# A change to a kernel

A Trainium2 kernel in raw Bass. Each change is traced through the code before it is run; then its result is given, and at the end why.

## The inputs

From the reference program:

~~~python
D_MODEL = 1024
BATCH = 1
SEQ = 256
DEPTH = 2
N_MIXERS = 2
PLE_DIM = 256
FFN_HIDDEN = ((8 * D_MODEL // 3 + 255) // 256) * 256
DA_HEADS = 8
DA_HEAD_DIM = D_MODEL // (2 * DA_HEADS)
Q_BLOCK = 128
NA_HEADS = 16
NA_HEAD_DIM = D_MODEL // NA_HEADS
GRID_W = 64
NA_KR = 8
NA_KC = 16
NORM_EPS = 1e-6
SUBLN_EPS = 1e-5
N_HEADS = 16
HEAD_DIM = D_MODEL // N_HEADS
HD = N_HEADS * HEAD_DIM
D_FF = ((8 * D_MODEL + 3 * 256 - 1) // (3 * 256)) * 256
BLOCK_Q = 128
N_A = DEPTH // 2
N_B = DEPTH - N_A
EPS = 1e-6
_drawn_inputs = setup_inputs
def setup_inputs(seed=0):
    out = dict(first_inputs(seed))
    for name, value in second_inputs(seed + 1).items():
        if name != "x":
            out[name + "_2"] = value
    return out
def setup_inputs(seed=0):
    import zlib
    import numpy as np
    out = dict(_drawn_inputs(seed))
    spreads = {}
    factors = {'norm_ple': 5.791,
     'da_lambda_k1': 8.0,
     'da_lambda_q2': 8.0,
     'na_b_qkv': 3.836,
     'attn_norm_g_2': 2.789,
     'shared_norm_g_2': 3.397,
     'shared_b_f_2': 5.372,
     'shared_k_norm_g_2': 8.0,
     'fox_q_norm_g_2': 8.0,
     'ple_norm_g_2': 8.0}
    for name, (base, spread) in spreads.items():
        noise = np.random.default_rng([zlib.crc32(name.encode()), seed]).standard_normal(out[name].shape)
        drawn = base * np.exp(spread * noise) if base else spread * noise
        out[name] = __import__('jax').numpy.asarray(drawn.astype(out[name].dtype))
    for name, factor in factors.items():
        out[name] = (out[name] * factor).astype(out[name].dtype)
    return out
~~~

## The kernel

This version passes the check below. Parts that the changes do not touch are left out, as marked.

~~~python
from contextlib import ExitStack
import math
import concourse.bass as bass
from concourse import mybir
F32 = mybir.dt.float32
F32R = mybir.dt.float32r
BF16 = mybir.dt.bfloat16
ALU = mybir.AluOpType
ACT = mybir.ActivationFunctionType
AX_X = mybir.AxisListType.X
P = 128
S = 256
T = S // P
D = 1024
KB = D // P
F = 2816
GC_COLS = 256
NG = F // GC_COLS
PD = 256
HG = 4
L_DA, L_NA, L_SB, L_FX = range(4)
LAYERS = 4
SCALE = 0.125
LAM_INIT = 0.8 - 0.6 * math.exp(-0.3 * 0)
MASKED = -1e30
RPB_ROW = 64
EPS = 1e-6
SUB_EPS = 1e-5
RING = 6
AHEAD = RING - 2
X_AT = {0: (0,), 2: (1, 2, 3)}
def splits(u):
    return u + 1 + min(u + 1, 2)
def landed(u):
    return 32 * (u // RING + (u % RING > 1))
LO_AHEAD = AHEAD - 1
U_QKV = 0
QK_UNITS, V_UNITS = KB // 2, KB // 4
GROUP_UNITS = QK_UNITS + V_UNITS
U_WO = U_QKV + HG * GROUP_UNITS
SIDE_SLOT = U_WO + 6
GAIN_SLOT = 14
U_GU0 = U_WO + KB
U_FFN = U_GU0 + 4
U_DOWN_LAST = U_FFN + 6 * (NG - 1)
U_PROJ = U_DOWN_LAST + 2
U_GATE = U_PROJ + 2
UNITS = U_GATE + KB
G_WO, G_DOWN, G_GATE, GROUPS = 4, 5, 6, 7
def outs(b, L, g):
    if b < 2:
        return GROUPS * L + g
    return (GROUPS - HG // 2) * L + (g // 2 if g < G_WO else g - HG // 2)
def count(labels):
    return {x: n + 1 for n, x in enumerate(labels)}
PE_STEPS = {
    L_DA: [["evacqk"], ["turnqk"], ["scores0"], ["scores1"], [], ["turnp0"], ["pv0", "turnp1"], ["pv1*"], ["turno*"]],
    L_NA: [["evacqk"], ["turnqk"], ["scores0"], ["scores1"], [], ["turnp0"], ["turnp1"], ["pvt*"]],
    L_SB: [["evacqk"], ["turnqk"], ["scores0"], ["scores1"], [], ["turnp0"], ["turnp1"], ["pvt*"]],
    L_FX: [["evacqk"], [], ["turnqk"], ["scores0"], ["scores1"], ["turnp0"], ["turnp1"], ["pvt*"]],
}
ACT_STEPS = {
    L_DA: [["evacqk"], ["turnqk"], [], ["exp0"], ["exp1"], ["turnp0"], ["pv0", "turnp1"], ["pv1*"], ["turno*"]],
    L_NA: [["evacqk"], ["turnqk"], [], ["exp0"], ["exp1"], ["turnp0"], ["turnp1"], ["pvt*"]],
    L_SB: [["evacqk"], ["turnqk"], [], ["exp0"], ["exp1"], ["turnp0"], ["turnp1"], ["pvt*"]],
    L_FX: [["evacqk"], [], ["turnqk"], [], ["exp0", "exp1+"], ["turnp0"], ["turnp1"], ["pvt*"]],
}
DVE_STEPS = {
    L_DA: [[], ["turnqk"], ["evacv", "scores0"], ["scores1"], ["post0"], ["post1"], ["pv0", "turnp1"], ["pv1*"],
           ["turno*"]],
    L_NA: [["evacqk"], ["turnqk"], ["evacv", "scores0"], ["scores1"], ["post0"], ["turnp0", "post1"], ["turnp1"],
           ["pvt*"]],
    L_SB: [[], [], ["evacv", "scores0"], ["scores1"], ["post0", "post1"], ["turnp0"], ["turnp1"], ["pvt*"]],
    L_FX: [["evacqk"], ["headnorm"], ["evacv"], ["mask", "scores0"], ["scores1", "post0"], ["turnp0", "post1"], ["turnp1"],
           ["pvt*"]],
}
V_WAITS = {L_DA: {"pv0": 8, "pv1": 9, "turno": 10}, L_NA: {"pvt": 8}, L_SB: {"pvt": 8}, L_FX: {"pvt": 8}}
def steps(tables, L, s, behind=False):
    found = []
    for j in range(HG)[::-1]:
        r = s - GROUP_UNITS * j - QK_UNITS
        if L == L_FX and j == 0 and r > 0:
            r = r if r == 1 else r - 1 if r > 2 else -1
        if 0 <= r < len(tables[L]) + 2:
            names = tables[L][r] if r < len(tables[L]) else []
            if j % 2 == 0 or L == L_FX and j < HG - 1:
                names = [x for x in names if x.rstrip("+*") not in V_WAITS[L]]
                names = names + [x + "+" for x in V_WAITS[L] if V_WAITS[L][x] == r]
            for name in names:
                late = name.endswith("+") or name.endswith("*") and j < HG - 1
                if late == behind:
                    found.append((name.rstrip("+*"), j))
    return found
def keys(L, t):
    return P if L >= L_SB and t == 0 else S
def split_scores(L):
    return L < L_SB
def p_blocks(L, t):
    n = keys(L, t) // P
    if L == L_DA:
        return [(0, b, k) for b in range(2) for k in range(n)]
    return [(q, b, k) for q in range(2) for b in range(2) for k in range(n)]
FORGET = {2: "flog", 3: "flogB", 5: "flogT", 6: "fcum"}
def halves_at(r):
    return (2 * r, 2 * r + 1)
def turn_events():
    ev = []
    for L in range(LAYERS):
        for s in range(UNITS):
# ... lines 110 to 112 left out
                if s in (first, first + 1):
                    ev += [("x", L, n, q) for q in halves_at(s - first)]
            if s == GAIN_SLOT and L == 0:
                ev.append(("gain", 1))
            if L == L_FX and s in FORGET:
                ev.append((FORGET[s], L))
            for name, j in steps(PE_STEPS, L, s) + steps(PE_STEPS, L, s, True):
                if name == "turnqk":
                    ev += [("qk", L, j, t) for t in range(T)]
                elif name.startswith("turnp"):
                    t = int(name[-1])
                    ev += [("p", L, j, t, n) for n in range(len(p_blocks(L, t)) // 4)]
                elif name in ("pv0", "pv1"):
                    ev.append(("pv", L, j, int(name[-1])))
                elif name in ("turno", "pvt"):
# ... lines 128 to 135 left out
EV_LIST = turn_events()
EV = {x: n for n, x in enumerate(EV_LIST)}
SPLIT = count([x for x in EV_LIST if x[0] in ("x", "o", "g", "side") or x[0] == "qk" and split_scores(x[1])])
NORMS = [(L, n) for L in range(2) for n in range(3)] + [(1, 3)] + [(L, n) for L in range(2, 4) for n in range(3)]
NORM = count(NORMS)
SUMS = {x: n for n, x in enumerate(NORMS)}
ATT = count([(L, j, t) for L in range(LAYERS) for j in range(HG) for t in range(T)])
SOFT = count([(L, j, t) for L in (L_DA, L_NA, L_FX) for j in range(HG) for t in range(T)])
GAIN_MIX, GAIN_FFN, GAIN_PLE = [0, 8, 48, 56], [16, 24, 64, 72], [32, 40, 80, 88]
GAIN_SHARED, GAIN_SUB, GAIN_K, GAIN_Q, GAIN_FINAL, GAIN_ROWS = 96, 104, 105, 106, 107, 115
def halves(q):
    return q // 2, q % 2
# ... lines 148 to 168 left out
def build(nc, a, out):
    ctx = ExitStack()
    with ctx:
        def sb(name, shape, dt=F32):
            return ctx.enter_context(nc.sbuf_tensor(name, shape, dt))
        def ps(name, shape):
            return ctx.enter_context(nc.psum_tensor(name, shape, F32))
        def sem(name):
            return ctx.enter_context(nc.semaphore(name))
# ... lines 178 to 183 left out
        ohi = sb("ohi", [P, KB, S], F32R)
        olo = sb("olo", [P, KB, S], F32R)
# ... lines 186 to 235 left out
        rpb_dram = nc.dram_tensor("rpb_scratch", (120, 2, RPB_ROW), F32, kind="Internal").ap()
        nfc_dram = nc.dram_tensor("nfc_scratch", (16, S), F32, kind="Internal").ap()
# ... lines 238 to 273 left out
        out_stored = sem("out_stored")
        def acc_wait(eng, L, g, b, last):
            jobs = HG + HG // 2
            if g < HG:
                done, own = g + (g + b // 2) // 2 + 1, b % 2 == 0
            else:
                done, own = jobs + 3 * (g - HG) + b + 1, b < 3
            if own:
                eng.wait_ge(acc_done, (jobs + 3 * (GROUPS - HG)) * L + done)
            else:
                eng.wait_ge(unit_done, UNITS * L + last + 1)
        def wait_out(eng, e):
            eng.wait_ge(turn_out[e % 2], e // 2 + 1)
        def rs(L, n, t):
            i = NORM[(L, n)] - 1
            return rstd[:, i, t:t + 1]
# ... lines 290 to 292 left out
        def gate_up(L):
            if L < 2:
                return a["ffn_w_gate"][L], a["ffn_w_up"][L], 0
            return a["ffn_w_gu_2"][L - 2], a["ffn_w_gu_2"][L - 2], F
# ... lines 297 to 303 left out
            def load(u, parts, turns=0):
                if not isinstance(turns, int) or u >= RING:
                    sp.wait_ge(lo_done, turns * 6 + splits(u - RING))
                for dst, src, n in parts:
                    sp.dma_start(dst, src).then_inc(weights_in[u % RING], 16 * n)
            def rows(w, kb, c0, c1):
                return w[kb * P:(kb + 1) * P, c0:c1]
            def gain_vector(name, r, n):
                sp.dma_start(gain_rows[r:r + n, :], a[name].rearrange("l (k p) -> (l k) p", p=P)).then_inc(gains_in, 16)
# ... lines 313 to 344 left out
            def gu_parts(L, u, b, c0):
                gate, up, at = gate_up(L)
                dst = raw[:, u % RING, :].rearrange("p (k s c) -> p s k c", k=2, s=2)
                parts = []
                for sx, (w, off) in enumerate(((gate, 0), (up, at))):
                    src = w[2 * b * P:(2 * b + 2) * P, bass.ds(c0 + off, GC_COLS)]
                    parts.append((dst[:, sx], src.rearrange("(k p) c -> p k c", p=P), 1))
                return parts
# ... lines 353 to 392 left out
                def proj_parts(u, half):
                    dst = raw[:, u % RING, :].rearrange("p (k c) -> p k c", k=2)
                    return [(dst, proj_w[L][:, half * 512:half * 512 + 512].rearrange("(k p) c -> p k c", p=P), 2)]
# ... lines 396 to 411 left out
        def _(pool):
            links = [0]
            def link(ins):
                links[0] += 1
                ins.then_inc(pool_link, 1)
                pool.wait_ge(pool_link, links[0])
# ... lines 418 to 421 left out
            for t in range(T):
                pool.iota(dist[:, t, :], pattern=[[-1, S]], base=t * P, channel_multiplier=1,
                          allow_small_or_imprecise_dtypes=True).then_inc(iota_ready, 1)
            def alibi(j):
                pool.wait_ge(dist_ready, T)
                for blk in range(2):
                    slope = 2.0 ** -(2 * j + blk + 1)
                    for t in range(T):
                        for par in range(2):
                            at = par * 512 + blk * 256
                            last = pool.tensor_scalar(bias[:, t, j, at:at + S], dist[:, t, :], -slope, 1.0 / SCALE,
                                                      ALU.mult, ALU.mult)
                last.then_inc(bias_ready, 1)
            def rms(dst, src, n, width, eps, ready):
                link(pool.tensor_scalar(dst, src, 1.0 / width, eps, ALU.mult, ALU.add))
                pool.tensor_tensor(dst, dst, powm[:, 0:n], ALU.pow).then_inc(ready, 1)
            def norm(L, n):
                i = NORM[(L, n)] - 1
                pool.wait_ge(ss_ready, 2 * (SUMS[(L, n)] + 1))
                if (L, n) == (2, 0):
                    for t in range(T):
                        link(pool.tensor_scalar(rstd[:, i, t:t + 1], ss[:, i, t:t + 1], 1.0 / D, v2[:, t:t + 1],
                                                ALU.mult, ALU.add))
                    pool.tensor_tensor(rstd[:, i, :], rstd[:, i, :], powm[:, 0:2], ALU.pow).then_inc(rstd_ready, 1)
                    return
                rms(rstd[:, i, :], ss[:, i, :], 2, D, EPS, rstd_ready)
                if (L, n) == (1, 3):
                    link(pool.tensor_scalar(v2[:, :], ss[:, i, :], EPS / D, EPS * EPS, ALU.mult, ALU.add))
            def load_side(L):
                if L:
                    pool.wait_ge(turned, EV[("side", L - 1)] + 1)
                pool.dma_start(side[:, :, :], side_x[L].rearrange("(t p) c -> p t c", p=P)).then_inc(side_in, 16)
            def head_rms(j):
                if j == 0:
                    link(pool.tensor_scalar(eps_h[:, :], ss[:, NORM[(L_FX, 0)] - 1, :], EPS / D, EPS * EPS,
                                            ALU.mult, ALU.add))
                for t in range(T):
                    pool.wait_ge(sh_ready, 2 * j + t + 1)
                    link(pool.tensor_scalar(r_h[:, t, :], ss_h[:, t, :], 1.0 / 64, eps_h[:, t:t + 1], ALU.mult,
                                            ALU.add))
                    pool.tensor_tensor(r_h[:, t, :], r_h[:, t, :], powm[:, 0:8], ALU.pow).then_inc(rh_ready, 1)
            def forget_load(j):
                pool.dma_start(bias[:, 1, j, :], nfc_dram[4 * j:4 * j + 4, :].rearrange("h (a c) -> a (h c)", a=1)
                               .to_broadcast([P, 4 * S])).then_inc(nfc_load[j], 16)
            def load_nab(j):
                src = a["na_b_qkv"].rearrange("a (s c) -> a s c", s=3)[:, :, j * 256:j * 256 + 256]
                pool.dma_start(nab[:, j % 2, :].rearrange("p (s c) -> p s c", s=3),
                               src.to_broadcast([P, 3, 256])).then_inc(nab_in[j % 2], 16)
# ... lines 470 to 490 left out
            def rpb_gather(t, r2, j):
                for par in range(2):
                    src = bass.AP(tensor=rpb_dram.tensor,
                                  offset=((4 * j + par) * 15 + 7 - 2 * t - r2) * RPB_ROW + 15 - 63,
                                  ap=[[1, 64], [2 * 15 * RPB_ROW, 2], [1, 256]])
                    dst = bias[64 * r2:64 * r2 + 64, t, j, par * 512:par * 512 + 512]
                    pool.dma_start(dst.rearrange("p (x c) -> p x c", x=2), src).then_inc(rpb_in, 16)
            def rpb_window(t, j):
                for par in range(2):
                    b = bias[:, t, j, par * 512:par * 512 + 512].rearrange("p (r c) -> p r c", c=64)
                    last = pool.tensor_tensor(b, b, window[:, ::-1].unsqueeze(1).to_broadcast([P, 8, 64]), ALU.add)
                return last
            alibi(0)
            for L in range(LAYERS):
# ... lines 505 to 515 left out
                for s in range(U_GU0):
                    if L == L_NA and s < U_WO and s % GROUP_UNITS == 0:
                        j = s // GROUP_UNITS
                        if j >= 2:
                            pool.wait_ge(bank_out[3], outs(3, L, 2))
                            load_nab(j)
                    for name, j in steps(PE_STEPS, L, s) + steps(PE_STEPS, L, s, True):
                        if L == L_FX and name == "evacqk":
                            if j:
                                head_rms(j)
                            if j + 1 < HG:
                                forget_load(j + 1)
                        if L == L_DA and name in ("pv0", "pv1"):
# ... lines 529 to 535 left out
                if L == L_DA:
                    pool.wait_ge(rpb_store, 16)
                    pool.wait_ge(z_ready, ATT[(L_DA, HG - 1, T - 1)])
                    pieces = [(t, j) for t in range(T) for j in range(HG)]
                    for n, (t, j) in enumerate(pieces):
# ... lines 541 to 544 left out
                        last = rpb_window(t, j)
                    last.then_inc(bias_ready, T)
                norm(L, 2)
                if L == 1:
                    norm(1, 3)
        @block.scalar
        def _(act):
            links = [0]
            def link(ins):
                links[0] += 1
                ins.then_inc(act_link, 1)
                act.wait_ge(act_link, links[0])
# ... lines 557 to 560 left out
            for t in range(T):
                act.wait_ge(iota_ready, t + 1)
                act.activation(dist[:, t, :], dist[:, t, :], ACT.Abs).then_inc(dist_ready, 1)
            def split(u, parts, turns=0):
                act.wait_ge(weights_in[u % RING], turns * 32 + landed(u))
                if not isinstance(turns, int) or u >= RING:
                    act.wait_ge(unit_done, turns * 6 + (u - RING + 1))
                for c0, c1, g in parts:
                    scale = 1.0 if g is None else gain[:, g:g + 1]
                    ins = act.activation(whi[:, u % RING, c0:c1], raw[:, u % RING, c0:c1], ACT.Copy, scale=scale)
                ins.then_inc(hi_done, 1)
            def split_first(u):
                for k in range(2):
                    g = GAIN_MIX[0] + 2 * u + k
                    act.wait_ge(part_in[2 * u + k], 16)
                    act.activation(whi[:, u, 512 * k:512 * k + 512], raw[:, u, 512 * k:512 * k + 512], ACT.Copy,
                                   scale=gain[:, g:g + 1]).then_inc(hi_done, 1)
            def split_ahead(L, s):
                u = UNITS * L + s + AHEAD
                if u < LAYERS * UNITS:
                    split(u, unit_parts(u // UNITS, u % UNITS))
            def norm(L, n):
                i, done = NORM[(L, n)] - 1, 2 * SUMS[(L, n)]
                for t in range(T):
                    if done + t:
                        act.wait_ge(ss_ready, done + t)
                    if (L, n) == (2, 0):
                        act.wait_ge(scaled_ready, t + 1)
                    act.activation(junk[:, :], (aT if (L, n) == (2, 0) else h)[:, t, :], ACT.Square,
                                   accum_out=ss[:, i, t:t + 1]).then_inc(ss_ready, 1)
            def turn_x(L, n, quarters):
                for q in quarters:
                    hf, t = halves(q)
                    e = EV[("x", L, n, q)]
                    act.wait_ge(turned, e + 1)
                    act.activation(xhi[:, 4 * hf:4 * hf + 4, t * P:(t + 1) * P],
                                   tb[e % 2][:, :].rearrange("p (k c) -> p k c", k=4), ACT.Copy).then_inc(turn_hi, 1)
            def attention(L, name, j):
                t = int(name[-1]) if name[-1] in "01" else 0
                B = j % 2
                kk = keys(L, t)
                zt = z[:, t, :].rearrange("p (x c) -> p x c", c=S)[:, :, 0:kk]
                if name == "evacqk":
                    if L == L_NA:
                        return
                    if L == L_FX:
                        for t in range(T):
                            acc_wait(act, L, j, t, GROUP_UNITS * j + QK_UNITS - 1)
                            act.activation(nab[:, t, 0:512], acc[t][:, :], ACT.Square).then_inc(sq_ready, 1)
                        return
                    act.wait_ge(rstd_ready, NORM[(L, 0)])
                    for t in range(T):
                        acc_wait(act, L, j, t, GROUP_UNITS * j + QK_UNITS - 1)
                        act.activation(qkv[:, B, t, 0:512], acc[t][:, :], ACT.Copy, scale=rs(L, 0, t))\
                            .then_inc(bank_out[t], 1)
                elif name == "turnqk":
                    if L == 2 and j == 0:
                        act.wait_ge(fin_ready, T)
                    for t in range(T):
                        e = EV[("qk", L, j, t)]
                        act.wait_ge(turned, e + 1)
                        src = tb[e % 2][:, :].rearrange("p (k c) -> p k c", k=4)
                        dst = qkT[:, :, t * P:(t + 1) * P]
                        if split_scores(L):
                            act.activation(dst, src, ACT.Copy).then_inc(turn_hi, 1)
# ... lines 626 to 671 left out
            def hidden_sig(L, t, bank):
                act.activation(aT[:, 0, t * 256:t * 256 + 256], bank[:, 0:256], ACT.Sigmoid, scale=rs(L, 1, t))\
                    .then_inc(sig_done, 1)
# ... lines 675 to 679 left out
            for L in range(LAYERS):
                base = UNITS * L
                for s in range(U_FFN):
# ... lines 683 to 688 left out
                    if L == 0 and s == 0:
                        split(2, unit_parts(0, 2))
                        split(3, unit_parts(0, 3))
                    for name, j in steps(ACT_STEPS, L, s):
                        attention(L, name, j)
                    split_ahead(L, s)
                    for name, j in steps(ACT_STEPS, L, s, True):
                        attention(L, name, j)
                    if L == 2 and s == 1:
                        act.wait_ge(bank_out[2], outs(2, L, 0))
                        act.wait_ge(bank_out[3], outs(3, L, 0))
                        norm(1, 3)
                    if s in (1, U_GU0 + 1):
# ... lines 702 to 731 left out
                hidden_sig(L, 0, acc[0])
                act.wait_ge(unit_done, base + U_GU0 + 4)
                hidden_sig(L, 1, acc[1])
                def ffn_body(i, peeled):
                    for b in range(6):
                        if b == 1:
                            for t in range(T):
                                e = EV[("g", L, 0, t)]
                                act.wait_ge(turned, i * 2 + (e + 1))
                                act.activation(ghi[:, :, t * P:(t + 1) * P],
                                               tb[e % 2][:, 0:256].rearrange("p (k c) -> p k c", k=2),
                                               ACT.Copy).then_inc(turn_hi, 1)
                        if peeled and b == 5:
                            for t in range(T):
                                e = EV[("g", L, NG - 1, t)]
                                act.wait_ge(turned, e + 1)
                                act.activation(ohi[:, 0:2, t * P:(t + 1) * P],
                                               tb[e % 2][:, 0:256].rearrange("p (k c) -> p k c", k=2),
                                               ACT.Copy).then_inc(turn_hi, 1)
                        if b == 4:
                            act.wait_ge(gu_done, i + (g0 + 2))
                            hidden_sig(L, 0, sc[:, 0, :])
                            act.wait_ge(unit_done, i * 6 + (base + U_FFN + 4))
                            hidden_sig(L, 1, sc[:, 1, :])
                        if peeled:
                            split_ahead(L, U_FFN + 6 * i + b)
                        else:
                            u = base + U_FFN + b + AHEAD
                            split(u, unit_parts(L, U_FFN + b + AHEAD), i)
# ... lines 761 to 787 left out
        def _(dve):
            links = [0]
            def link(ins):
                links[0] += 1
                ins.then_inc(dve_link, 1)
                dve.wait_ge(dve_link, links[0])
            def split(u, parts, turns=0):
                dve.wait_ge(hi_done, turns * 6 + splits(u))
                for c0, c1, g in parts:
                    w, hi, lo = (x[:, u % RING, c0:c1] for x in (raw, whi, wlo))
                    if g is None:
                        ins = dve.tensor_tensor(lo, w, hi.bitcast(F32), ALU.subtract)
                    else:
                        ins = dve.scalar_tensor_tensor(out=lo, in0=w, scalar=gain[:, g:g + 1],
                                                       in1=hi.bitcast(F32), op0=ALU.mult, op1=ALU.subtract)
                ins.then_inc(lo_done, 1)
            def split_first(u):
                for k in range(2):
                    g = GAIN_MIX[0] + 2 * u + k
                    w, hi, lo = (x[:, u, 512 * k:512 * k + 512] for x in (raw, whi, wlo))
                    dve.wait_ge(hi_done, 2 * u + k + 1)
                    dve.scalar_tensor_tensor(out=lo, in0=w, scalar=gain[:, g:g + 1], in1=hi.bitcast(F32),
                                             op0=ALU.mult, op1=ALU.subtract).then_inc(lo_done, 1)
            def split_ahead(L, s):
                u = UNITS * L + s + LO_AHEAD
                if u < LAYERS * UNITS:
                    split(u, unit_parts(u // UNITS, u % UNITS))
            def lo_half(label, lo, hi, src, e, turns=0, per=0):
                dve.wait_ge(turn_hi, turns * per + SPLIT[label])
                dve.tensor_tensor(lo, src, hi.bitcast(F32), ALU.subtract).then_inc(turn_out[e % 2], 1)
            def turn_x(L, n, quarters):
                for q in quarters:
                    hf, t = halves(q)
                    e = EV[("x", L, n, q)]
                    at = (slice(None), slice(4 * hf, 4 * hf + 4), slice(t * P, (t + 1) * P))
                    lo_half(("x", L, n, q), xlo[at], xhi[at],
                            tb[e % 2][:, :].rearrange("p (k c) -> p k c", k=4), e)
            def add_to_h(L, g, last, quarters):
                for q in quarters:
                    hf, t = halves(q)
                    acc_wait(dve, L, g, q, last)
                    hq = h[:, t, hf * 512:hf * 512 + 512]
                    dve.tensor_tensor(hq, acc[q][:, :], hq, ALU.add).then_inc(bank_out[q], 1)
            def gated_side(L, quarters):
                for q in quarters:
                    hf, t = halves(q)
                    c = slice(hf * 512, hf * 512 + 512)
                    dve.wait_ge(gate_sig, 4 * L + q + 1)
                    dve.wait_ge(proj_out, 4 * L + q + 1)
                    dve.tensor_tensor(aT[:, t, c], aT[:, t, c], z[:, t, c], ALU.mult).then_inc(gated, 1)
                    dve.wait_ge(gated, 4 * L + q + 1)
                    dve.tensor_tensor(h[:, t, c], h[:, t, c], aT[:, t, c], ALU.add).then_inc(bank_out[q], 1)
            def final_scaled():
                for q in range(4):
                    dve.wait_ge(bank_out[q], outs(q, 2, 0))
                for t in range(T):
                    dve.tensor_tensor(aT[:, t, :], h[:, t, :], fin_gain[:, :], ALU.mult).then_inc(scaled_ready, 1)
            def final_norm():
                dve.wait_ge(rstd_ready, NORM[(1, 3)])
                dve.wait_ge(turned, EV[("x", 2, 0, 3)] + 1)
                for t in range(T):
                    dve.scalar_tensor_tensor(out=h[:, t, :], in0=h[:, t, :], scalar=rs(1, 3, t),
                                             in1=fin_gain[:, :], op0=ALU.mult, op1=ALU.mult).then_inc(fin_ready, 1)
            def scores(L, j, t):
# ... lines 852 to 856 left out
                elif L in (L_NA, L_SB):
                    dve.wait_ge(bias_ready, HG + T)
                elif L == L_FX:
                    dve.wait_ge(bias_ready, HG + T + j + 1)
# ... lines 861 to 907 left out
            def attention(L, name, j):
                t = int(name[-1]) if name[-1] in "01" else 0
                B = j % 2
                if name in ("evacqk", "evacv"):
# ... lines 912 to 916 left out
                    if L == L_NA and not half:
                        dve.wait_ge(nab_in[B], 16 * (j // 2 + 1))
                        for t in range(T):
                            acc_wait(dve, L, j, t, GROUP_UNITS * j + QK_UNITS - 1)
                            dve.scalar_tensor_tensor(out=qkv[:, B, t, 0:512], in0=acc[t][:, :],
                                                     scalar=rs(L, 0, t), in1=nab[:, B, 0:512], op0=ALU.mult,
                                                     op1=ALU.add).then_inc(bank_out[t], 1)
                    elif half:
                        for t in range(T):
                            acc_wait(dve, L, j, 2 + t, GROUP_UNITS * (j + 1) - 1)
                            dst = qkv[:, :, t, 512:768]
                            src = acc[2 + t][:, :].rearrange("p (x c) -> p x c", x=2)
# ... lines 929 to 932 left out
                            else:
                                dve.tensor_scalar(dst, src, rs(L, 0, t), None, ALU.mult).then_inc(bank_out[2 + t], 1)
                    if L == L_FX and not half:
                        for t in range(T):
# ... lines 937 to 976 left out
                elif name in ("turno", "pvt"):
                    e = EV[("o", L, j)]
                    at = (slice(None), slice(2 * j, 2 * j + 2))
                    lo_half(("o", L, j), olo[at], ohi[at], tb[e % 2][:, :].rearrange("p (k c) -> p k c", k=2), e)
            def hidden(L, banks, wait_base, turns=0, per=0):
                for t in range(T):
                    sg = aT[:, 0, t * 256:t * 256 + 256]
                    dve.wait_ge(sig_done, turns * per + (wait_base + t + 1))
                    dve.scalar_tensor_tensor(out=sg, in0=banks[t][:, 256:512], scalar=rs(L, 1, t), in1=sg,
                                             op0=ALU.mult, op1=ALU.mult).then_inc(gmid, 1)
                for t in range(T):
                    sg = aT[:, 0, t * 256:t * 256 + 256]
                    dve.wait_ge(gmid, turns * per + (wait_base + t + 1))
                    dve.scalar_tensor_tensor(out=aT[:, 1, t * 256:t * 256 + 256], in0=banks[t][:, 0:256],
                                             scalar=rs(L, 1, t), in1=sg, op0=ALU.mult, op1=ALU.mult)\
                        .then_inc(gu_out, 1)
# ... lines 993 to 1002 left out
            for L in range(LAYERS):
                base = UNITS * L
                for s in range(U_FFN):
# ... lines 1006 to 1058 left out
                        link(dve.tensor_scalar(f[:, :, :], f[:, :, :], 0.0, 1.0 / SCALE, ALU.min, ALU.mult))
                        dve.scalar_tensor_tensor(out=f2[:, :, :], in0=f2[:, :, :], scalar=1.0 / SCALE,
                                                 in1=f[:, :, :], op0=ALU.mult, op1=ALU.subtract).then_inc(f_ready, 1)
                    for name, j in steps(DVE_STEPS, L, s):
                        attention(L, name, j)
                    split_ahead(L, s)
                    for name, j in steps(DVE_STEPS, L, s, True):
                        attention(L, name, j)
                    if L == L_DA and s == GAIN_SLOT:
                        e = EV[("gain", 1)]
                        dve.wait_ge(turned, e + 1)
                        dve.tensor_copy(gain[:, 16:GAIN_ROWS], tb[e % 2][:, 16:GAIN_ROWS]).then_inc(turn_out[e % 2], 1)
                        wait_out(dve, e)
                        g2 = gain[:, GAIN_MIX[L_SB]:GAIN_MIX[L_SB] + KB]
                        dve.tensor_tensor(g2, g2, gain[:, GAIN_FINAL:GAIN_ROWS], ALU.mult)
                        dve.tensor_scalar(gain[:, GAIN_SUB:GAIN_SUB + 1], gain[:, GAIN_SUB:GAIN_SUB + 1],
                                          1.0 - LAM_INIT, None, ALU.mult).then_inc(gains_ready, 1)
                        dve.wait_ge(gains_ready, 1)
                    if L == L_DA and s == 3:
# ... lines 1078 to 1104 left out
                def ffn_body(i, peeled):
                    for b in range(6):
                        if b == 1:
                            for t in range(T):
                                e = EV[("g", L, 0, t)]
                                at = (slice(None), slice(None), slice(t * P, (t + 1) * P))
                                lo_half(("g", L, 0, t), glo[at], ghi[at],
                                        tb[e % 2][:, 0:256].rearrange("p (k c) -> p k c", k=2), e, i, 2)
                        if peeled and b == 5:
                            for t in range(T):
                                e = EV[("g", L, NG - 1, t)]
                                at = (slice(None), slice(0, 2), slice(t * P, (t + 1) * P))
                                lo_half(("g", L, NG - 1, t), olo[at], ohi[at],
                                        tb[e % 2][:, 0:256].rearrange("p (k c) -> p k c", k=2), e)
                        if b == 4:
                            hidden(L, [sc[:, t, :] for t in range(T)], 2 * NG * L + 2, i, 2)
                        if peeled:
                            split_ahead(L, U_FFN + 6 * i + b)
                        else:
                            split(base + U_FFN + b + LO_AHEAD, unit_parts(L, U_FFN + b + LO_AHEAD), i)
# ... lines 1125 to 1142 left out
        def _(pe):
            def use(e, turns=0):
                if e >= 2:
                    pe.wait_ge(turn_out[e % 2], turns + e // 2)
            def ready(u, turns=0):
                pe.wait_ge(lo_done, turns * 6 + splits(u))
            def three(dst, xh, xl, wh, wl, first, last):
                pe.matmul(dst, xh, wh, start=first, stop=False)
                pe.matmul(dst, xh, wl, start=False, stop=False)
                return pe.matmul(dst, xl, wh, start=False, stop=last)
            def wide_unit(L, s, kb, xh, xl, first, last, g, turns=0):
                u = UNITS * L + s
                ready(u, turns)
                for b in range(4):
                    half, t = halves(b)
                    cols = slice(half * 512, half * 512 + 512)
                    if first and outs(b, L, g):
                        pe.wait_ge(bank_out[b], outs(b, L, g))
                    ins = three(acc[b][:, :], xh[:, kb, t * P:(t + 1) * P], xl[:, kb, t * P:(t + 1) * P],
                                whi[:, u % RING, cols], wlo[:, u % RING, cols], first, last)
                    if last and b < 3:
                        ins.then_inc(acc_done, 1)
                ins.then_inc(unit_done, 1)
            def wide_last(L, s, kb, xh, xl, g, behind):
                ready(UNITS * L + s + 1)
                for b in range(4):
                    half, t = halves(b)
                    cols = slice(half * 512, half * 512 + 512)
                    for k in range(2):
                        u = UNITS * L + s + k
                        ins = three(acc[b][:, :], xh[:, kb + k, t * P:(t + 1) * P], xl[:, kb + k, t * P:(t + 1) * P],
                                    whi[:, u % RING, cols], wlo[:, u % RING, cols], False, k == 1)
                        if b == 3:
                            ins.then_inc(unit_done, 1)
                        elif k == 1:
                            ins.then_inc(acc_done, 1)
                        behind(b, k)
            def x_wait(L, n, s, first, t):
                if s in (first, first + 2):
                    wait_out(pe, EV[("x", L, n, (2 if s > first else 0) + t)])
            def first_pair(L, n, s, behind, h_start=None):
                wait_out(pe, EV[("x", L, n, 0)])
                for t in range(T):
# ... lines 1186 to 1205 left out
            def qkv_unit(L, s):
# ... lines 1207 to 1217 left out
                        cols = slice(512 * k, 512 * k + 512)
                        ins = three(acc[bank][:, :], xhi[:, kb + k, t * P:(t + 1) * P],
                                    xlo[:, kb + k, t * P:(t + 1) * P], whi[:, u % RING, cols],
                                    wlo[:, u % RING, cols], first and k == 0, last and k == 1)
                    if last and t == 0:
                        ins.then_inc(acc_done, 1)
                ins.then_inc(unit_done, 1)
            def gu_unit(L, s, b, turns=0):
                u = UNITS * L + s
                ready(u, turns)
                for t in range(T):
                    dst = acc[t][:, :] if s < U_FFN else sc[:, t, :]
                    x_wait(L, 1, s, U_GU0, t)
                    if b == 0 and s >= U_FFN:
                        if isinstance(turns, int) and turns == 0:
                            pe.wait_ge(z_ready, ATT[(L, HG - 1, T - 1)])
                        else:
                            pe.wait_ge(gu_out, turns * 2 + (2 * NG * L + t + 1))
                    for k in range(2):
                        ins = three(dst, xhi[:, 2 * b + k, t * P:(t + 1) * P],
                                    xlo[:, 2 * b + k, t * P:(t + 1) * P],
                                    whi[:, u % RING, 512 * k:512 * k + 512],
                                    wlo[:, u % RING, 512 * k:512 * k + 512], b == 0 and k == 0, b == 3 and k == 1)
                    if b == 3 and t == 0:
                        ins.then_inc(gu_done, 1)
                ins.then_inc(unit_done, 1)
# ... lines 1244 to 1258 left out
            def turn(e, blocks, width=P):
                for n, src in enumerate(blocks):
                    rows, cols = src.shape[0], src.shape[1]
                    ins = pe.transpose(tb[e % 2][0:cols, n * rows:(n + 1) * rows], src, ident[0:rows, 0:rows])
                ins.then_inc(turned, 1)
            def turn_x(L, n, quarters, h_ready):
                for q in quarters:
                    hf, t = halves(q)
                    e = EV[("x", L, n, q)]
                    use(e)
                    h_ready(q)
                    turn(e, [h[:, t, (4 * hf + k) * P:(4 * hf + k + 1) * P] for k in range(4)])
            def attention(L, name, j):
                t = int(name[-1]) if name[-1] in "01" else 0
                B = j % 2
                if name == "turnqk":
                    for t in range(T):
                        e = EV[("qk", L, j, t)]
                        use(e)
                        pe.wait_ge(bank_out[t], GROUPS * L + j + 1)
                        turn(e, [qkv[:, B, t, k * P:(k + 1) * P] for k in range(4)])
                elif name.startswith("scores"):
                    for tt in range(T):
                        wait_out(pe, EV[("qk", L, j, tt)])
                    n = ATT[(L, j, t)] - 1
                    if n:
# ... lines 1285 to 1302 left out
                elif name.startswith("turnp"):
# ... lines 1304 to 1307 left out
                    else:
                        pe.wait_ge(p_ready, SOFT[(L, j, t)] - SOFT[(L_DA, HG - 1, T - 1)])
                    blocks = p_blocks(L, t)
                    for n in range(len(blocks) // 4):
# ... lines 1312 to 1343 left out
                elif name == "turno":
                    e = EV[("o", L, j)]
                    use(e)
                    for t in range(T):
                        wait_out(pe, EV[("pv", L, j, t)])
                    turn(e, [o[:, t, k * P:(k + 1) * P] for k in range(2) for t in range(T)])
            def turn_g(L, g, wait, turns=0):
                for t in range(T):
                    e = EV[("g", L, g, t)]
                    use(e, turns)
                    pe.wait_ge(gu_out, turns * 2 + (wait + t + 1))
                    turn(e, [aT[:, 1, t * 256 + k * P:t * 256 + (k + 1) * P] for k in range(2)])
            def down_unit(L, s, b, g, first, last, turns=0):
                gh, gl = (ohi, olo) if last is not None else (ghi, glo)
                if b == 0:
                    for t in range(T):
                        e = EV[("g", L, g, t)]
                        pe.wait_ge(turn_out[e % 2], turns + (e // 2 + 1))
                wide_unit(L, s, b, gh, gl, first, bool(last), G_DOWN, turns)
            def spin(n):
                for _ in range(n):
                    pe.matmul(sc[:, 0, 0:P], ident[:, :], ident[:, :], start=True, stop=True)
# ... lines 1366 to 1369 left out
            for L in range(LAYERS):
                def h_start(q, L=L):
                    if L == 0:
                        pe.wait_ge(x_in[q], 16)
                    else:
                        pe.wait_ge(bank_out[q], outs(q, L, 0))
                def h_ffn(q):
                    pe.wait_ge(bank_out[q], outs(q, L, G_WO + 1))
                def behind_wo(b, k):
                    if (b, k) in ((2, 0), (3, 0)):
                        turn_x(L, 1, [b - 2], h_ffn)
                def behind_gate(b, k):
                    if L + 1 < LAYERS and (b, k) in ((2, 1), (3, 1)):
                        turn_x(L + 1, 0, [b - 2], lambda q: h_start(q, L + 1))
                for s in range(U_FFN):
# ... lines 1385 to 1423 left out
                        pass
                    elif s < U_WO:
                        qkv_unit(L, s)
                    elif s < U_WO + KB - 2:
                        kb = s - U_WO
                        wait_out(pe, EV[("o", L, kb // 2)])
                        wide_unit(L, s, kb, ohi, olo, kb == 0, False, G_WO)
                    elif s < U_GU0:
                        wait_out(pe, EV[("o", L, HG - 1)])
                        wide_last(L, s, KB - 2, ohi, olo, G_WO, behind_wo)
                    else:
                        gu_unit(L, s, s - U_GU0)
                    for name, j in steps(PE_STEPS, L, s, True):
                        attention(L, name, j)
                def ffn_body(i, first=False, last=False):
                    for b in range(4):
                        if b == 1:
                            turn_g(L, 0, 2 * NG * L, i)
                        gu_unit(L, U_FFN + b, b, i)
                    for b in range(2):
                        if last and b == 1:
                            turn_g(L, NG - 1, 2 * NG * L + 2 * (NG - 1))
                        down_unit(L, U_FFN + 4 + b, b, 0, first and b == 0, None, i)
# ... lines 1447 to 1452 left out
                for b in range(2):
                    proj_unit(L, U_PROJ + b, b)
                    turn_x(L, 2, halves_at(b), lambda q: pe.wait_ge(bank_out[q], outs(q, L, G_DOWN + 1)))
                for kb in range(KB - 2):
                    if kb in (0, 4):
# ... lines 1458 to 1461 left out
_INS = ['x', 'p', 'norm_mix', 'norm_ffn', 'norm_ple', 'norm_final', 'da_w_qkv', 'da_w_o', 'da_lambda_q1',
# ... lines 1463 to 1467 left out
def kernel(**inputs):
# ... lines 1469 to 1474 left out
    for name in _INS:
        x = _np.ascontiguousarray(inputs[name])
        arrays[f"in_{name}"] = x
        args[name] = nc.dram_tensor(f"in_{name}", x.shape, _mybir.dt.from_np(x.dtype), kind="ExternalInput").ap()
    out = nc.dram_tensor("out", (1, S, D), _mybir.dt.float32, kind="ExternalOutput").ap()
# ... lines 1480 to 1483 left out
~~~

## The check

Each version is built for the chip and then run in the instruction-level simulator with its race detector on. The run must end, and the outputs must be finite and agree with the reference within bounds. A version can fail by a data race, a semaphore race, a deadlock, NaN or inf, wrong values, a read of memory that it has not written, or a refusal by the build. The simulator fills memory that was never written with NaN and refuses most reads of bytes that still belong to an earlier tile.

## Change 1, to the kernel above

~~~diff
--- before.py
+++ after.py
@@ -57,13 +57,13 @@
     L_DA: [["evacqk"], ["turnqk"], ["scores0"], ["scores1"], [], ["turnp0"], ["pv0", "turnp1"], ["pv1*"], ["turno*"]],
     L_NA: [["evacqk"], ["turnqk"], ["scores0"], ["scores1"], [], ["turnp0"], ["turnp1"], ["pvt*"]],
     L_SB: [["evacqk"], ["turnqk"], ["scores0"], ["scores1"], [], ["turnp0"], ["turnp1"], ["pvt*"]],
-    L_FX: [["evacqk"], [], ["turnqk"], ["scores0"], ["scores1"], ["turnp0"], ["turnp1"], ["pvt*"]],
+    L_FX: [["evacqk"], [], ["turnqk0", "turnqk1/"], ["scores0"], ["scores1"], ["turnp0"], ["turnp1"], ["pvt*"]],
 }
 ACT_STEPS = {
     L_DA: [["evacqk"], ["turnqk"], [], ["exp0"], ["exp1"], ["turnp0"], ["pv0", "turnp1"], ["pv1*"], ["turno*"]],
     L_NA: [["evacqk"], ["turnqk"], [], ["exp0"], ["exp1"], ["turnp0"], ["turnp1"], ["pvt*"]],
     L_SB: [["evacqk"], ["turnqk"], [], ["exp0"], ["exp1"], ["turnp0"], ["turnp1"], ["pvt*"]],
-    L_FX: [["evacqk"], [], ["turnqk"], [], ["exp0", "exp1+"], ["turnp0"], ["turnp1"], ["pvt*"]],
+    L_FX: [["evacqk"], [], ["turnqk0", "turnqk1+"], [], ["exp0", "exp1+"], ["turnp0"], ["turnp1"], ["pvt*"]],
 }
 DVE_STEPS = {
     L_DA: [[], ["turnqk"], ["evacv", "scores0"], ["scores1"], ["post0"], ["post1"], ["pv0", "turnp1"], ["pv1*"],
@@ -75,21 +75,27 @@
            ["pvt*"]],
 }
 V_WAITS = {L_DA: {"pv0": 8, "pv1": 9, "turno": 10}, L_NA: {"pvt": 8}, L_SB: {"pvt": 8}, L_FX: {"pvt": 8}}
-def steps(tables, L, s, behind=False):
+LAST_PV = 6
+def last_steps(tables):
+    place = "/" if tables is PE_STEPS else "+"
+    return [["pv0", "turnp1", "pv1" + place], ["turno" + place], [], [], []]
+def steps(tables, L, s, place="front"):
     found = []
-    for j in range(HG)[::-1]:
+    for j in (range(HG) if L == L_FX and s == GROUP_UNITS + QK_UNITS else range(HG)[::-1]):
         r = s - GROUP_UNITS * j - QK_UNITS
         if L == L_FX and j == 0 and r > 0:
             r = r if r == 1 else r - 1 if r > 2 else -1
         if 0 <= r < len(tables[L]) + 2:
             names = tables[L][r] if r < len(tables[L]) else []
+            if L == L_DA and j == HG - 1 and r >= LAST_PV:
+                names = last_steps(tables)[r - LAST_PV]
             if j % 2 == 0 or L == L_FX and j < HG - 1:
                 names = [x for x in names if x.rstrip("+*") not in V_WAITS[L]]
                 names = names + [x + "+" for x in V_WAITS[L] if V_WAITS[L][x] == r]
             for name in names:
                 late = name.endswith("+") or name.endswith("*") and j < HG - 1
-                if late == behind:
-                    found.append((name.rstrip("+*"), j))
+                if place == ("middle" if name.endswith("/") else "behind" if late else "front"):
+                    found.append((name.rstrip("+*/"), j))
     return found
 def keys(L, t):
     return P if L >= L_SB and t == 0 else S
@@ -100,6 +106,10 @@
     if L == L_DA:
         return [(0, b, k) for b in range(2) for k in range(n)]
     return [(q, b, k) for q in range(2) for b in range(2) for k in range(n)]
+def all_steps(L, s):
+    return [x for place in ("front", "middle", "behind") for x in steps(PE_STEPS, L, s, place)]
+def tiles_of(name):
+    return [int(name[-1])] if name[-1] in "01" else range(T)
 FORGET = {2: "flog", 3: "flogB", 5: "flogT", 6: "fcum"}
 def halves_at(r):
     return (2 * r, 2 * r + 1)
@@ -116,9 +126,9 @@
                 ev.append(("gain", 1))
             if L == L_FX and s in FORGET:
                 ev.append((FORGET[s], L))
-            for name, j in steps(PE_STEPS, L, s) + steps(PE_STEPS, L, s, True):
-                if name == "turnqk":
-                    ev += [("qk", L, j, t) for t in range(T)]
+            for name, j in all_steps(L, s):
+                if name.startswith("turnqk"):
+                    ev += [("qk", L, j, t) for t in tiles_of(name)]
                 elif name.startswith("turnp"):
                     t = int(name[-1])
                     ev += [("p", L, j, t, n) for n in range(len(p_blocks(L, t)) // 4)]
@@ -519,7 +529,7 @@
                         if j >= 2:
                             pool.wait_ge(bank_out[3], outs(3, L, 2))
                             load_nab(j)
-                    for name, j in steps(PE_STEPS, L, s) + steps(PE_STEPS, L, s, True):
+                    for name, j in all_steps(L, s):
                         if L == L_FX and name == "evacqk":
                             if j:
                                 head_rms(j)
@@ -613,10 +623,10 @@
                         acc_wait(act, L, j, t, GROUP_UNITS * j + QK_UNITS - 1)
                         act.activation(qkv[:, B, t, 0:512], acc[t][:, :], ACT.Copy, scale=rs(L, 0, t))\
                             .then_inc(bank_out[t], 1)
-                elif name == "turnqk":
+                elif name.startswith("turnqk"):
                     if L == 2 and j == 0:
                         act.wait_ge(fin_ready, T)
-                    for t in range(T):
+                    for t in tiles_of(name):
                         e = EV[("qk", L, j, t)]
                         act.wait_ge(turned, e + 1)
                         src = tb[e % 2][:, :].rearrange("p (k c) -> p k c", k=4)
@@ -692,7 +702,7 @@
                     for name, j in steps(ACT_STEPS, L, s):
                         attention(L, name, j)
                     split_ahead(L, s)
-                    for name, j in steps(ACT_STEPS, L, s, True):
+                    for name, j in steps(ACT_STEPS, L, s, "behind"):
                         attention(L, name, j)
                     if L == 2 and s == 1:
                         act.wait_ge(bank_out[2], outs(2, L, 0))
@@ -1062,7 +1072,7 @@
                     for name, j in steps(DVE_STEPS, L, s):
                         attention(L, name, j)
                     split_ahead(L, s)
-                    for name, j in steps(DVE_STEPS, L, s, True):
+                    for name, j in steps(DVE_STEPS, L, s, "behind"):
                         attention(L, name, j)
                     if L == L_DA and s == GAIN_SLOT:
                         e = EV[("gain", 1)]
@@ -1150,6 +1160,9 @@
                 pe.matmul(dst, xh, wh, start=first, stop=False)
                 pe.matmul(dst, xh, wl, start=False, stop=False)
                 return pe.matmul(dst, xl, wh, start=False, stop=last)
+            def middle(L, s):
+                for name, j in steps(PE_STEPS, L, s, "middle"):
+                    attention(L, name, j)
             def wide_unit(L, s, kb, xh, xl, first, last, g, turns=0):
                 u = UNITS * L + s
                 ready(u, turns)
@@ -1162,6 +1175,8 @@
                                 whi[:, u % RING, cols], wlo[:, u % RING, cols], first, last)
                     if last and b < 3:
                         ins.then_inc(acc_done, 1)
+                    if b == 1 and U_WO <= s < U_GU0:
+                        middle(L, s)
                 ins.then_inc(unit_done, 1)
             def wide_last(L, s, kb, xh, xl, g, behind):
                 ready(UNITS * L + s + 1)
@@ -1221,6 +1236,8 @@
                                     wlo[:, u % RING, cols], first and k == 0, last and k == 1)
                     if last and t == 0:
                         ins.then_inc(acc_done, 1)
+                    if t == 0:
+                        middle(L, s)
                 ins.then_inc(unit_done, 1)
             def gu_unit(L, s, b, turns=0):
                 u = UNITS * L + s
@@ -1271,8 +1288,8 @@
             def attention(L, name, j):
                 t = int(name[-1]) if name[-1] in "01" else 0
                 B = j % 2
-                if name == "turnqk":
-                    for t in range(T):
+                if name.startswith("turnqk"):
+                    for t in tiles_of(name):
                         e = EV[("qk", L, j, t)]
                         use(e)
                         pe.wait_ge(bank_out[t], GROUPS * L + j + 1)
@@ -1433,7 +1450,7 @@
                         wide_last(L, s, KB - 2, ohi, olo, G_WO, behind_wo)
                     else:
                         gu_unit(L, s, s - U_GU0)
-                    for name, j in steps(PE_STEPS, L, s, True):
+                    for name, j in steps(PE_STEPS, L, s, "behind"):
                         attention(L, name, j)
                 def ffn_body(i, first=False, last=False):
                     for b in range(4):
~~~

### Trace

1. Hunks in order.
 - `PE_STEPS` and `ACT_STEPS` for `L_FX`: `turnqk` becomes `turnqk0` plus `turnqk1/` on TensorE and `turnqk1+` on ScalarE. It touches `tb`, `turned` and `turn_out`.
 - `steps`: `behind` becomes `place`. `L_FX` slot 10 walks j upward. `L_DA` j = 3 takes `last_steps` from r = 6.
 - `all_steps`, `tiles_of`: new helpers.
 - `turn_events`: walks front, middle, behind.
 - Pool loop: uses `all_steps`.
 - ScalarE `turnqk` branch: prefix match, `tiles_of`.
 - ScalarE and VectorE late calls: `"behind"` for `True`.
 - TensorE: `middle`, called in `wide_unit` after b = 1 and in `qkv_unit` after t = 0; `turnqk` branch by tile; late call by `"behind"`.

2. Constants: `GROUP_UNITS` = 6, `QK_UNITS` = 4, `U_WO` = 24, `U_GU0` = 32. For `L_FX`, j = 0 has r = 0 at slot 4 and r = 1 at 5. Slot 6 maps to -1, then r = 2 falls at 7, 3 at 8, 5 at 10 and 8 at 13. For j = 1, 2, 3, r = 2 falls at 12, 18 and 24.

3. Is every middle entry really issued on TensorE? Slots 7, 12 and 18 are below 24 and lead to `qkv_unit`; slot 24 satisfies `s < U_WO + KB - 2` = 30 and leads to `wide_unit`, whose test `U_WO <= s < U_GU0` holds. `L_DA` slots 28 and 29 are also below 30, so neither lands in `wide_last`, which has no call. Part of the branch chain is left out (a case ending in `pass`), and so is the head of `qkv_unit`; the printed cases serve all six slots.

4. Do the suffixes sort correctly? `"turnqk1/"` meets `"middle" if name.endswith("/")` and is stripped to `turnqk1`. `"turnqk1+"` is late, so behind. For `L_FX` j < 3 the filter strips only `+*`, but `turnqk1/` is not in `V_WAITS` either way. `last_steps` has five lists, and r runs to `len + 1` = 10 at most, so index 4 is the highest. No index error.

5. Do TensorE, ScalarE and VectorE keep one event order? `L_FX` slot 18: TensorE has `turnqk0` j = 2 in front, `turnqk1` in the middle, and `pvt` j = 1 behind. `turn_events` gives the same order. ScalarE has `turnqk0` in front; its behind list goes j = 2 first, so `turnqk1`, then `pvt` j = 1. Slot 24 repeats this with j = 3 and j = 2. Slots 7 and 12 hold only the two turns. The orders agree.

6. Can `turn_out[e % 2]` be met by the wrong increment, now that two tiles are separated? `use(e)` waits for `e // 2` increments of that parity before the transpose of e is issued, so event e - 2 has been emptied first. Each parity advances in event order whichever engine empties it. The waits keep their meaning, since each index comes from `EV`.

7. Can `turnqk1` in the middle stall for ever? At slot 7 it needs event e - 2, which is `fcum` of slot 6, and `bank_out[1] >= 7*3 + 0 + 1` = 22, produced around `headnorm` at slot 5. ScalarE reaches its `turnqk1` after `split_ahead(L, 7)`, unit base + 11, which waits for `unit_done` base + 6, that is, unit 5. TensorE is then inside unit 7. Slot 8 `scores0` waits for both tiles through `wait_out`; ScalarE empties tile 1 at the end of slot 7 without needing slot 8. At slot 24, unit base + 28 wants unit 22 finished, likewise past. No cycle.

8. Is `dst` of ScalarE's `turnqk` branch overwritten too early? ScalarE writes tile t only after `turned` for that event, and that transpose follows `scores1` of the previous group on TensorE. The Trainium skill says MATMULs start and complete in program order, so the old reads are finished. Later `scores` wait for both tiles. This closes.

9. Does a transpose inside an open accumulation harm `acc`? The middle work comes after acc[0] and acc[1] in `wide_unit` and after t = 0 in `qkv_unit`. The turns write `tb[e % 2]`, a separate tensor from `acc`; `first_mm`, as the PSUM page of the Trainium skill states it, clears bits only in the output's own bank. The variable `ins` is local to each function, so `ins.then_inc(unit_done, 1)` still falls on the last matmul of the unit. The destination of `pv` is left out.

10. `L_DA` j = 3: r = 6 is slot 28.
 - TensorE now issues `pv0`, `turnp1`, half the unit, `pv1`, then the other half. ScalarE and VectorE take `pv0`, `turnp1` in front and `pv1` behind.
 - `pv1` needs `turnp1` emptied: that is front work on the emptying engines, before their splits. ScalarE split 32 follows and wants unit 26 done; VectorE split 31 wants `hi_done` from ScalarE slot 27. Neither waits on the second half of unit 28.
 - Slot 29: TensorE turns `o` in the middle after `wait_out` of both `pv` events. These finish in slot 28's behind work, with Pool's part also reached at slot 28 because `all_steps` includes middle.
 - The others do `turno` behind at 29. Slot 30's `wide_last` waits `wait_out(pe, EV[("o", L, 3)])`, already issued.
 
 The bodies of `pv0` and `pv1` are left out.

11. Could moving `turno` from slot 30 to 29 invert it against the `side` event (`SIDE_SLOT` = 30), the x turns, or the `SPLIT` count? It now precedes everything of slot 30 in `turn_events`, on TensorE, and on both emptying engines. Slots 28 and 29 hold no other late group: j = 2 has r = 12 and 13, beyond 10, and its `turno` was behind slot 26. That also serves `kb` = 4 and 5 at slots 28 and 29.

12. The upward walk at `L_FX` slot 10: j = 0 has r = 5, j = 1 has r = 0, others are negative.
 - ScalarE does `turnp0` j = 0, then squares the accumulators of j = 1. VectorE does `turnp0`, `post1`, then `evacqk` j = 1.
 - Does this delay form a loop? `turnp0` needs `post0` of slot 9, and `post1` needs `exp1`, behind slot 9 on ScalarE. Neither needs `evacqk` j = 1.
 - The accumulators of j = 1 are required free only at unit 12, and `headnorm` j = 1 is at slot 11. Pool's `head_rms(1)` waits on `sh_ready` and simply runs later.
 - The only event at this slot is `turnp0`, so `EV` does not shift.
 
 The waits guarding `nab` on VectorE are left out, but both emptying engines still take group 0's evacuation before group 1's.

13. Names: `tiles_of("turnqk0")` is [0], and `tiles_of("turnqk")` is range(2) for other layers, so DA, NA and SB are unchanged there. VectorE's tables retain plain `turnqk` in DA and NA, and FX never lists it there. The `fin_ready` wait applies to L = 2 only. `middle` calls `attention`, defined later in the same scope but before any unit is issued.

14. No fault was found on the printed lines. The riskiest new access is `pv1` in the middle of slot 28, followed by `turno` in slot 29, because their bodies are partly unseen; `use(e)` with the `wait_out` of each `pv` event is what orders them. The forecast is that the version runs to the end and agrees with the reference.

Verdict before the run: it passes the check (chance of passing: 87 in 100).

### Result

The version passed the check. It also gave the right result on a Trainium2 chip.

## Why change 1 passed

A near version deadlocked:

~~~text
DeadlockException: Deadlock detected!
simulate(): machine quiescent with 29 timeline(s) still parked — deadlock:
  core 0 I-1112: parked on SemWait { wait: SyncWait { sync_type: semaphore, id: 146, ant_name: Some("ss_ready"), wait_mode: sem_ge_imm, wait_value: Some(24), wait_reg: None }, receive_overhead_ns: 35 }
  core 0 I-2672: parked on SemWait { wait: SyncWait { sync_type: semaphore, id: 127, ant_name: Some("turned"), wait_mode: sem_ge_imm, wait_value: Some(215), wait_reg: None }, receive_overhead_ns: 8 }
[cut]
~~~

From that version to this one (the hunks that bear on the fault; 6 others are left out):

~~~diff
--- before.py
+++ after.py
@@ -77,7 +77,7 @@
 V_WAITS = {L_DA: {"pv0": 8, "pv1": 9, "turno": 10}, L_NA: {"pvt": 8}, L_SB: {"pvt": 8}, L_FX: {"pvt": 8}}
 LAST_PV = 6
-LAST_STEPS = [lambda names: names + ["pv1+"], lambda names: ["turno+"]]
-def in_the_middle(L, s):
-    return L == L_DA and s - GROUP_UNITS * (HG - 1) - QK_UNITS in range(LAST_PV, LAST_PV + len(LAST_STEPS))
+def last_steps(tables):
+    place = "/" if tables is PE_STEPS else "+"
+    return [["pv0", "turnp1", "pv1" + place], ["turno" + place], [], [], []]
 def steps(tables, L, s, place="front"):
     found = []
@@ -1159,5 +1161,8 @@
                 pe.matmul(dst, xh, wl, start=False, stop=False)
                 return pe.matmul(dst, xl, wh, start=False, stop=last)
-            def wide_unit(L, s, kb, xh, xl, first, last, g, turns=0, middle=None):
+            def middle(L, s):
+                for name, j in steps(PE_STEPS, L, s, "middle"):
+                    attention(L, name, j)
+            def wide_unit(L, s, kb, xh, xl, first, last, g, turns=0):
                 u = UNITS * L + s
                 ready(u, turns)
@@ -1171,6 +1176,6 @@
                     if last and b < 3:
                         ins.then_inc(acc_done, 1)
-                    if b == 1 and middle:
-                        middle()
+                    if b == 1 and U_WO <= s < U_GU0:
+                        middle(L, s)
                 ins.then_inc(unit_done, 1)
             def wide_last(L, s, kb, xh, xl, g, behind):
@@ -1233,6 +1238,5 @@
                         ins.then_inc(acc_done, 1)
                     if t == 0:
-                        for name, g in steps(PE_STEPS, L, s, "middle"):
-                            attention(L, name, g)
+                        middle(L, s)
                 ins.then_inc(unit_done, 1)
             def gu_unit(L, s, b, turns=0):
@@ -1444,6 +1445,5 @@
                         kb = s - U_WO
                         wait_out(pe, EV[("o", L, kb // 2)])
-                        wide_unit(L, s, kb, ohi, olo, kb == 0, False, G_WO,
-                                  middle=lambda: behind(L, s) if in_the_middle(L, s) else None)
+                        wide_unit(L, s, kb, ohi, olo, kb == 0, False, G_WO)
                     elif s < U_GU0:
                         wait_out(pe, EV[("o", L, HG - 1)])
~~~

The change could most easily break at `L_FX` slot 24. There j = 3 gives r = 24 - 18 - 4 = 2, so `turnqk1/` is a middle step, but slot 24 is `U_WO` and goes to `wide_unit`, not `qkv_unit`. `if b == 1 and U_WO <= s < U_GU0:` followed by `middle(L, s)` issues it.

In the near version `wide_unit` called only `behind(L, s) if in_the_middle(L, s)`, and `in_the_middle` demands `L == L_DA`. Only `qkv_unit` walked the "middle" list. `EV` still counted `("qk", L_FX, 3, 1)`, yet TensorE never issued its transpose, so `turned` stayed one short of `EV` from there on.

The message fits. One wait is for `turned` >= 215. The other is for `ss_ready` >= 24, which matches Pool's `2 * (SUMS[(L, n)] + 1)` at (3, 1), with `SUMS` 11: the last layer's second norm, after its attention. Likely the wait for 215 is the missing turn or an event after it. Part of `turn_events` is left out, so that number cannot be recounted. A later event's increment of `turned` could even satisfy the missing event's wait and let ScalarE read a `tb` that its transpose never wrote.

The deciding rule comes from the code: every event counted in `EV` must have exactly one TensorE instruction raising `turned`. The chip run of the passing version was right; the near version on a chip is not run.

The trace in hindsight. The forecast was right. Step 3 decided it: it lists slots 7, 12, 18 and 24 for `L_FX` and 28 and 29 for `L_DA`, and sends 24, 28 and 29 to `wide_unit`, where the new test holds. That is the line the near version lacked. Step 14 names `pv1` at slot 28 as the riskiest place, while the near version broke at slot 24.

Steps 3, 7, 9, 10 and 12 rest partly on left-out lines: the head of `qkv_unit`, the place where `bank_out[1]` reaches 22, the bodies of `pv0` and `pv1`, and the waits that guard `nab`. The pass settles those doubts for the simulator, and the chip run gave the right result.

To carry over. When a step table gains a new place of issue, list every slot where such a step falls and check that the function serving that slot issues it. A counted event with no increment leaves every later wait on the shared counter one short.
